# A change to a kernel

A Trainium2 kernel in raw Bass. Each change is traced through the code before it is run; then its result is given, and at the end why.

## The inputs

From the reference program:

~~~python
D_MODEL = 2048
BATCH = 1
SEQ = 256
DEPTH = 2
DEC_BATCH = 8
DEC_SEQ = 8
PAST_LEN = 2048
PAGE_SIZE = 128
N_A_LAYERS = DEPTH // 2
N_B_LAYERS = DEPTH - N_A_LAYERS
CONV_A_WIDTH = 31
FFN_CONV_WIDTH = 3
D_FF = ((8 * D_MODEL // 3 + 255) // 256) * 256
HEAD_DIM = 64
N_HEADS = D_MODEL // HEAD_DIM
N_KV_HEADS = max(1, N_HEADS // 8)
GROUP = N_HEADS // N_KV_HEADS
WINDOW = 128
BLOCK = WINDOW
DN_ALPHA = (2.0 * DEPTH) ** 0.25
DN_BETA = (8.0 * DEPTH) ** -0.25
LN_EPS = 1e-5
NEG_BIG = -1e30
kernel_name = 'yoco_conformer_swa_sink_decoder_step'
_drawn_inputs = setup_inputs
def setup_inputs(seed: int = 0) -> dict:
    key = jax.random.key(seed)
    ks = jax.random.split(key, 32)
    nrm = lambda k, shape, scale: jax.random.normal(k, shape, dtype=jnp.float32) * scale
    D, F, KVW = D_MODEL, D_FF, N_KV_HEADS * HEAD_DIM
    return {
        'x_prompt': nrm(ks[0], (BATCH, SEQ, D), 1.0),
        'x_sample': nrm(ks[1], (DEC_BATCH, DEC_SEQ, D), 1.0),
        'state_conv_a': nrm(ks[2], (N_A_LAYERS, DEC_BATCH, CONV_A_WIDTH - 1, D), 0.5),
        'state_ffn_conv': nrm(ks[3], (DEPTH, DEC_BATCH, FFN_CONV_WIDTH - 1, F), 1.0),
        'cache_k_win': nrm(ks[4], (DEC_BATCH, WINDOW, N_KV_HEADS, HEAD_DIM), 1.0),
        'cache_v_win': nrm(ks[5], (DEC_BATCH, WINDOW, N_KV_HEADS, HEAD_DIM), 1.0),
        'a_w_in': nrm(ks[6], (N_A_LAYERS, D, 2 * D), D ** -0.5),
        'a_b_in': nrm(ks[7], (N_A_LAYERS, 2 * D), 0.02),
        'a_w_dw': nrm(ks[8], (N_A_LAYERS, CONV_A_WIDTH, D), CONV_A_WIDTH ** -0.5),
        'a_b_dw': nrm(ks[9], (N_A_LAYERS, D), 0.02),
        'a_norm_g': 1.0 + nrm(ks[10], (N_A_LAYERS, D), 0.02),
        'a_norm_b': nrm(ks[11], (N_A_LAYERS, D), 0.02),
        'a_w_out': nrm(ks[12], (N_A_LAYERS, D, D), D ** -0.5 * DN_BETA),
        'a_b_out': nrm(ks[13], (N_A_LAYERS, D), 0.02),
        'w_kv': nrm(ks[14], (D, 2 * KVW), D ** -0.5),
        'b_w_q': nrm(ks[15], (N_B_LAYERS, D, N_HEADS * HEAD_DIM), D ** -0.5),
        'b_sinks': nrm(ks[16], (N_B_LAYERS, N_HEADS), 0.5),
        'b_w_o': nrm(ks[17], (N_B_LAYERS, N_HEADS * HEAD_DIM, D), (N_HEADS * HEAD_DIM) ** -0.5 * DN_BETA),
        'f_w_up': nrm(ks[18], (DEPTH, D, 2 * F), D ** -0.5),
        'f_w_dw': nrm(ks[19], (DEPTH, FFN_CONV_WIDTH, F), FFN_CONV_WIDTH ** -0.5),
        'f_b_dw': nrm(ks[20], (DEPTH, F), 0.02),
        'f_w_down': nrm(ks[21], (DEPTH, F, D), F ** -0.5 * DN_BETA),
        'ln_mix_g': 1.0 + nrm(ks[22], (DEPTH, D), 0.02),
        'ln_mix_b': nrm(ks[23], (DEPTH, D), 0.02),
        'ln_ffn_g': 1.0 + nrm(ks[24], (DEPTH, D), 0.02),
        'ln_ffn_b': nrm(ks[25], (DEPTH, D), 0.02),
    }
def setup_inputs(seed=0):
    import zlib
    import numpy as np
    out = dict(_drawn_inputs(seed))
    spreads = {}
    factors = {'a_b_dw': 5.772,
     'a_norm_g': 8.0,
     'a_norm_b': 8.0,
     'a_b_out': 3.623,
     'b_sinks': 4.59,
     'f_b_dw': 8.0}
    for name, (base, spread) in spreads.items():
        noise = np.random.default_rng([zlib.crc32(name.encode()), seed]).standard_normal(out[name].shape)
        drawn = base * np.exp(spread * noise) if base else spread * noise
        out[name] = __import__('jax').numpy.asarray(drawn.astype(out[name].dtype))
    for name, factor in factors.items():
        out[name] = (out[name] * factor).astype(out[name].dtype)
    return out
~~~

## The kernel

This version passes the check below. Parts that the changes do not touch are left out, as marked.

~~~python
from contextlib import ExitStack, nullcontext
from collections import namedtuple
import numpy as np
import concourse.bass as bass
from concourse import mybir
F32 = mybir.dt.float32
F32R = mybir.dt.float32r
ALU = mybir.AluOpType
ACT = mybir.ActivationFunctionType
AXX = mybir.AxisListType.X
P = 128
D = 2048
KD = D // P
SEQ = 256
NB, NQ = 8, 8
NS = NB * NQ
T = SEQ + NS
# ... lines 18 to 25 left out
NSEG = T // SEG
PSEG = SEQ // SEG
SEGW = HIST + SEG
HD = 64
NH = 32
WINDOW = 128
SKEYS = WINDOW + NQ
ALPHA = float((2.0 * LAYERS) ** 0.25)
EPS = 1e-5
QSCALE = float(HD ** -0.5)
BATCHES = [(0, 1), (1, 2), (2, 4), (4, 8), (8, 12), (12, 16)]
NBT = len(BATCHES)
POOL_TAPS = 12
POOL_ADDS = POOL_TAPS - 1
DVE_TAPS = CW - POOL_TAPS
MASKED = 1e35
TX = T + 2
DEFERRED = 7
LATE = [(0, 3), (3, 6), (6, 9), (9, 12), (12, 16)]
NLATE = len(LATE)
MID = [(0, 3), (3, 6), (6, 8), (8, 10), (10, 12), (12, 14), (14, 16)]
GQ = KD // 2
UNITS = 2
ROUNDS = 2 * NB // UNITS
Phase = namedtuple("Phase", "name base groups kt")
def phases():
    out, base = {}, 0
    order = [("w_in", 2 * KD, 8), ("w_out", KD, 8)]
    for l in range(LAYERS):
        if l == 1:
            order += [("w_kv", 4, 8), ("w_q", KD, 8), ("w_o0", KD, 4), ("w_o1", KD, 4)]
        for h in range(2):
            order += [(f"up{l}{h}", 2 * HALF, 8), (f"down{l}{h}", KD, HALF // 2)]
    for name, groups, kt in order:
        out[name] = Phase(name, base, groups, kt)
        base += groups
    return out
PARAMS = [("b_in", (2 * KD, 1)), ("w_dw", (KD, CW)), ("b_dw", (KD, 1)), ("norm_g", (KD, 1)), ("norm_b", (KD, 1)),
          ("b_out", (KD, 1)), ("f_w_dw", (LAYERS * KF, FW)), ("f_b_dw", (LAYERS * KF, 1)),
          ("mix_g", (LAYERS * KD, 1)), ("mix_b", (LAYERS * KD, 1)), ("ffn_g", (LAYERS * KD, 1)),
          ("ffn_b", (LAYERS * KD, 1)), ("sinks", (NH, 1)), ("sinks_s", (2, 1))]
CONSTS = [("ident", (P,)), ("ones_mean", (P,)), ("ones_tile", (P,)), ("dist", (3, P)), ("dist_s", (SKEYS + WINDOW,)),
          ("negslope", (NH, 1)), ("negslope_s", (2, 1)), ("eps", (1,)), ("own_rows", (UNITS,))]
def columns(table):
    at, out = 0, {}
    for name, shape in table:
        n = int(np.prod(shape))
        out[name] = (at, n, shape)
        at += n
    return out, at
def trunk_kernel(nc, io):
    ph = phases()
    pcols, n_params = columns(PARAMS)
    ccols, n_consts = columns(CONSTS)
    with ExitStack() as ctx:
        def sb(name, shape, dt=F32):
            return ctx.enter_context(nc.sbuf_tensor(name, shape, dt))
        def sem(name):
            return ctx.enter_context(nc.semaphore(name))
        def bank(name):
            return ctx.enter_context(nc.psum_tensor(name, [P, 512], F32))
        xr = sb("xr", [P, KD, T])
        xhx = sb("xh", [P, KD, TX], F32R)
        xlx = sb("xl", [P, KD, TX], F32R)
        xh, xl = xhx[:, :, 0:T], xlx[:, :, 0:T]
        CHUNK = HALF // 2 * P
        w_raw = sb("w_raw", [P, 4, CHUNK])
        w_hi = sb("w_hi", [P, 4, CHUNK], F32R)
        w_lo = sb("w_lo", [P, 4, CHUNK], F32R)
        params = sb("params", [P, n_params])
        consts = sb("consts", [P, n_consts])
        work = sb("work", [P, 2, T])
        rows4 = sb("rows4", [P, 4, T])
        acc_sum, acc_sq, shift, rstd = (rows4[:, i, :] for i in range(4))
        probs_t = rows4[:, :, :].rearrange("p a b -> p (a b)")[:, 0:6 * P]
        ffn_in = sb("ffn_in", [P, KF, NB, FW - 1])
        ffn_out = sb("ffn_out", [P, KF, NB + 1, FW - 1])
        gate_s = sb("gate_s", [P, NB, FW - 1 + NQ])
        with nc.sbuf_tensor("conv_y", [P, KD, T], F32) as conv_y, \
# ... lines 105 to 112 stand in the diff
                nc.sbuf_tensor("v_p", [P, 2, 4 * HD], F32) as v_p, \
                nc.sbuf_tensor("v_n", [P, NB // UNITS, 4 * HD], F32) as v_n, \
                nc.sbuf_tensor("qo", [P, KD, T], F32) as qo, \
                nc.sbuf_tensor("q_st", [P, 2, SEQ], F32) as q_st, \
                nc.sbuf_tensor("q_s", [P, 2, NB, 8, NQ], F32) as q_s, \
                nc.sbuf_tensor("probs", [P, 2, 3, P], F32) as probs, \
                nc.sbuf_tensor("smx", [P, 6, 6], F32) as smx, \
                nc.sbuf_tensor("q_shift", [P, T], F32) as q_shift, \
                nc.sbuf_tensor("sinks_raw", [P, NH + 2, 1], F32) as sinks_raw, \
                nc.sbuf_tensor("q_cols", [P, 2], F32) as q_cols, \
                nc.sbuf_tensor("mrow", [P, T], F32) as mrow:
            pass
        with nc.sbuf_tensor("behind_h", [P, DEFERRED, 2, T], F32R), \
                nc.sbuf_tensor("ux", [P, 2, KD, TX], F32R) as ux:
            pass
        h_split = sb("h_split", [P, HALF, 2, T], F32R)
        hh, hl = h_split[:, :, 0, :], h_split[:, :, 1, :]
        uxh, uxl = ux[:, 0, :, :], ux[:, 1, :, :]
        unscaled = {1: (uxh, uxl, "mix", 0), 2: (xhx, xlx, "ffn", 0), 3: (uxh, uxl, "mix", 1)}
        acc = [bank("acc0"), bank("acc1")]
        sc = [bank("sc0"), bank("sc1")]
        pt = [bank("pt0"), bank("pt1")]
        ot = bank("ot")
        st = bank("st")
        def par(name):
            a, n, shape = pcols[name]
            return params[:, a:a + n].rearrange("p (i t) -> p i t", t=shape[1])
        def const(name):
            a, n, shape = ccols[name]
            v = consts[:, a:a + n]
            return v.rearrange("p (i t) -> p i t", t=shape[1]) if len(shape) == 2 else v
        ident, ones_mean, ones_tile = const("ident"), const("ones_mean"), const("ones_tile")
        v_t = work[:, :, :]
        probs_s = [ffn_out[:, :, :, :].rearrange("p a b c -> p (a b c)")[:, b * UNITS * SKEYS:(b + 1) * UNITS * SKEYS]
                   .rearrange("p (u k) -> p u k", u=UNITS) for b in range(2)]
        work_flat = work[:, :, :].rearrange("p a b -> p (a b)")
        s_probs_t, s_probs_tn = work_flat[:, 0:UNITS * P], work_flat[:, UNITS * P:2 * UNITS * P]
        s_negmax, s_rowsum, s_sinkexp = smx[:, 1, 4:6], smx[:, 2, 4:6], smx[:, 3, 4:6]
        s_denom, s_rdenom = smx[:, 4, 4:6], smx[:, 5, 4:6]
        rowmax, negmax = smx[:, 0, :], smx[:, 1, 0:4]
        rowsum, sinkexp = smx[:, 2, 0:4], smx[:, 3, 0:4]
        denom, rdenom = smx[:, 4, 0:4], smx[:, 5, 0:4]
        raw_loaded = [sem(f"raw_loaded{s}") for s in range(4)]
        hi_ready, lo_ready = sem("hi_ready"), sem("lo_ready")
        multiplied = sem("multiplied")
        bank_read = [sem("bank_read0"), sem("bank_read1")]
        x_loaded = [sem(f"x_loaded{b}") for b in range(NBT)]
        tables_loaded = sem("tables_loaded")
        rhs_hi_ready, rhs_ready = sem("rhs_hi_ready"), sem("rhs_ready")
        zero_ready = sem("zero_ready")
        hist_loaded, state_saved, useg_built = sem("hist_loaded"), sem("state_saved"), sem("useg_built")
        prod_ready, parts_joined = sem("prod_ready"), sem("parts_joined")
        products_summed, sum_taken = sem("products_summed"), sem("sum_taken")
        dve_taps, pool_taps, conv0_done = sem("dve_taps"), sem("pool_taps"), sem("conv0_done")
        shift_ready, shift_taken, shifted = sem("shift_ready"), sem("shift_taken"), sem("shifted")
        squared, square_added = sem("squared"), sem("square_added")
        sum_added, sq_added = sem("sum_added"), sem("sq_added")
        mean_taken = sem("mean_taken")
        mean_ready, mean_squared, moments_ready = sem("mean_ready"), sem("mean_squared"), sem("moments_ready")
        var_ready, std_ready, rstd_ready = sem("var_ready"), sem("std_ready"), sem("rstd_ready")
        centered, scaled, applied = sem("centered"), sem("scaled"), sem("applied")
        ffn_in_loaded, ffn_out_saved = sem("ffn_in_loaded"), sem("ffn_out_saved")
        gate_taken, taps_done, gelu_done = sem("gate_taken"), sem("taps_done"), sem("gelu_done")
        h_hi_ready, h_ready = sem("h_hi_ready"), sem("h_ready")
        cache_loaded, kv_saved = sem("cache_loaded"), sem("kv_saved")
        v_transposed, v_taken = sem("v_transposed"), sem("v_taken")
        new_keys_placed, q_ready = sem("new_keys_placed"), sem("q_ready")
        q_shift_ready, sinks_scaled, q_cols_taken = sem("q_shift_ready"), sem("sinks_scaled"), sem("q_cols_taken")
        scores_ready, scores_read, softmax_step = sem("scores_ready"), sem("scores_read"), sem("softmax_step")
        exp_done, probs_turned, probs_taken = sem("exp_done"), sem("probs_turned"), sem("probs_taken")
        out_ready, out_read = sem("out_ready"), sem("out_read")
        s_scores_ready, s_scores_read, s_step = sem("s_scores_ready"), sem("s_scores_read"), sem("s_step")
        s_exp_done, s_turned, s_taken = sem("s_exp_done"), sem("s_turned"), sem("s_taken")
        s_out_ready, s_out_read = sem("s_out_ready"), sem("s_out_read")
        att_hi_ready, att_ready = sem("att_hi_ready"), sem("att_ready")
        last_applied, y_saved = sem("last_applied"), sem("y_saved")
        ux_hi_ready, ux_ready, rows_ready = sem("ux_hi_ready"), sem("ux_ready"), sem("rows_ready")
        fix_step, gate_fixed = sem("fix_step"), sem("gate_fixed")
        mid_fix, mid_scaled, mid_shifted, mid_applied = (sem(f"mid_{n}") for n in ("fix", "scaled", "shifted", "applied"))
        late_scaled, late_shifted = sem("late_scaled"), sem("late_shifted")
        late_applied, late_hi_ready, late_ready = sem("late_applied"), sem("late_hi_ready"), sem("late_ready")
        def chunk(p, ip, par_, j):
            return 2 * p.base + 4 * ip + 2 * par_ + j
        def splits(p, ip, par_, j):
            if p.base == 0 and isinstance(ip, int) and ip == 0:
                return 2 * j + par_ + 1
            return chunk(p, ip, par_, j) + 1
        def group_done(p, ip, par_):
            return chunk(p, ip, par_, 0) + 2
        def bank_count(p, ip):
            return p.base // 2 + ip + 1
        RHS_X, RHS_CONV = 0, NBT
        ATT = [(slice(0, 2), slice(0, SEQ)), (slice(2, GQ), slice(0, SEQ)), (slice(0, GQ), slice(SEQ, T)),
               (slice(GQ, KD), slice(0, T))]
        def s_bank(h):
            return sc[0] if h > ROUNDS // 2 and h % 2 else st
        def cached(u):
            return slice(NQ * u, NQ * u + WINDOW)
        def new_keys(u):
            return slice(WINDOW * (1 - u), WINDOW * (1 - u) + NQ)
        def own(v):
            return v.rearrange("p a (i u) k -> p a i u k", u=UNITS)
        def s_units(h):
            a, first = h // (ROUNDS // 2), UNITS * (h % (ROUNDS // 2))
            return a, [first + u for u in range(UNITS)]
        def over_tiles(row, n):
            return bass.AP(row.tensor, row.offset, [row.ap[0], [0, n], [1, T]])
        order = list(ph.values())
        after = {a.name: b for a, b in zip(order, order[1:])}
        block = ctx.enter_context(nc.Block())
        @block.sync
        def _(sp):
            def load(p, ip, par_, wait=True, chunks=(0, 1)):
                for j in chunks:
                    slot, n = 2 * par_ + j, p.kt * P
                    if wait:
                        sp.wait_ge(lo_ready, splits(p, ip - 1, par_, j) if p.base == 0 and isinstance(ip, int)
                                   else chunk(p, ip, par_, j) - 3)
                    sp.dma_start(w_raw[:, slot, 0:n], io[p.name][2 * ip + par_, :, j * n:(j + 1) * n]
                                 ).then_inc(raw_loaded[slot], 16)
            for p in order:
                first = 0
                if p.base == 0:
                    def load_x(b):
                        lo, hi = BATCHES[b]
                        sp.dma_start(xr[:, lo:hi, :], io["x"][:, lo:hi, :]).then_inc(x_loaded[b], 16)
                    load(p, 0, 0, wait=False, chunks=(0,))
                    load_x(0)
                    load(p, 0, 1, wait=False, chunks=(0,))
                    for b in range(1, NBT - 2):
                        load_x(b)
                    load(p, 0, 0, wait=False, chunks=(1,))
                    load_x(NBT - 2)
                    load(p, 0, 1, wait=False, chunks=(1,))
                    load_x(NBT - 1)
                    first = 2
                    load(p, 1, 0)
                    sp.dma_start(params[:, :], io["params"]).then_inc(tables_loaded, 16)
                    sp.dma_start(consts[:, :], io["consts"]).then_inc(tables_loaded, 16)
                    sp.dma_start(hist[:, 0, :, :], io["conv_state"][:, 0]).then_inc(hist_loaded, 16)
                    load(p, 1, 1)
                    sp.dma_start(hist[:, 1:KD, :, :], io["conv_state"][:, 1:KD]).then_inc(hist_loaded, 16)
                with sp.Fori(first, p.groups // 2) as ip:
                    load(p, ip, 0)
                    load(p, ip, 1)
            for lo, hi in BATCHES[2:]:
                lo = 0 if lo == 2 else lo
                if hi < KD:
                    sp.wait_ge(applied, KD + hi)
                else:
                    sp.wait_ge(last_applied, hi - lo)
                sp.dma_start(io["y"][:, lo:hi, :], xr[:, lo:hi, :]).then_inc(y_saved, 16)
            sp.wait_ge(y_saved, 16 * (NBT - 2))
        @block.gpsimd
        def _(pool):
            def conv_taps(i):
                for n in range(1, POOL_TAPS):
                    pool.wait_ge(prod_ready, POOL_TAPS * i + n + 1)
                    if n > 1:
                        pool.wait_ge(pool_taps, POOL_ADDS * i + n - 1)
                    pool.tensor_tensor(prods[:, n, :], prods[:, n, :], prods[:, n - 1, :], ALU.add
                                       ).then_inc(pool_taps, 1)
            conv_taps(0)
            pool.dma_start(ffn_in[:, :, :, :], io["ffn_state"][0]).then_inc(ffn_in_loaded, 16)
            pool.dma_start(io["kc_out"], io["k_cache"][:, NQ:WINDOW, :]).then_inc(kv_saved, 16)
            pool.dma_start(io["vc_out"], io["v_cache"][:, NQ:WINDOW, :]).then_inc(kv_saved, 16)
            with pool.Fori(1, KD - 1) as i:
                conv_taps(i)
            pool.wait_ge(h_ready, KF)
            pool.dma_start(io["ffn_state_out"][0], ffn_out[:, :, :, :]).then_inc(ffn_out_saved, 16)
            pool.dma_start(ffn_in[:, :, :, :], io["ffn_state"][1]).then_inc(ffn_in_loaded, 16)
            pool.wait_ge(multiplied, 2 * ph["w_kv"].base)
            for u in range(UNITS):
                pool.dma_start(own(kc_t[:, :, :, :])[:, :, :, u, cached(u)], own(io["k_cache_t"])[:, :, :, u, :]
                               ).then_inc(cache_loaded, 16)
            pool.dma_start(v_c[:, :, :], io["v_cache"].rearrange("n k c -> k n c")).then_inc(cache_loaded, 16)
            pool.wait_ge(bank_read[0], bank_count(ph["w_kv"], 1))
            pool.wait_ge(bank_read[1], bank_count(ph["w_kv"], 1))
# ... lines 291 to 298 left out
        def _(pe):
# ... lines 300 to 306 left out
                    if rhs_wait is not None:
                        pe.wait_ge(rhs_wait[0], rhs_wait[1] + k + 1)
                    wh, wl = w_hi[:, slot, i * P:(i + 1) * P], w_lo[:, slot, i * P:(i + 1) * P]
                    out = acc[par_][:, 0:width]
                    first, last = k == 0, k == 2 * p.kt - 1
                    pe.matmul(out, wh, hi[:, k, 0:width], start=first, stop=False)
                    pe.matmul(out, wh, lo[:, k, 0:width], start=False, stop=False)
                    mm = pe.matmul(out, wl, hi[:, k, 0:width], start=False, stop=last)
                mm.then_inc(multiplied, 1)
            def project_group(p, ip, par_, hi, lo, rhs_wait=None, width=T):
                for j in range(2):
                    project_chunk(p, ip, par_, j, hi, lo, rhs_wait, width)
            def project_first_pair(p, hi, lo, event):
                for par_ in range(2):
                    if p.base:
                        pe.wait_ge(bank_read[par_], bank_count(p, 0) - 1)
                for b, (first, end) in enumerate(BATCHES):
                    pe.wait_ge(rhs_ready, event + b + 1)
                    for par_ in range(2):
                        for k in range(first, end):
                            j, i = k // p.kt, k % p.kt
                            if i == 0:
                                pe.wait_ge(lo_ready, splits(p, 0, par_, j))
                            slot = 2 * par_ + j
                            wh, wl = w_hi[:, slot, i * P:(i + 1) * P], w_lo[:, slot, i * P:(i + 1) * P]
                            out = acc[par_][:, 0:T]
                            pe.matmul(out, wh, hi[:, k, :], start=(k == 0), stop=False)
                            pe.matmul(out, wh, lo[:, k, :], start=False, stop=False)
                            mm = pe.matmul(out, wl, hi[:, k, :], start=False, stop=(k == KD - 1))
                            if i == p.kt - 1:
                                n = {(0, 0): 1, (1, 0): 0, (0, 1): 2, (1, 1): 1}[(par_, j)]
                                if n:
                                    mm.then_inc(multiplied, n)
            def project_pairs(p, hi, lo, last=None, first=1):
                with pe.Fori(first, p.groups // 2 - (last is not None)) as ip:
                    project_group(p, ip, 0, hi, lo)
                    project_group(p, ip, 1, hi, lo)
                if last is not None:
                    ip = p.groups // 2 - 1
                    project_group(p, ip, 0, hi, lo)
                    project_chunk(p, ip, 1, 0, hi, lo)
                    last()
                    project_chunk(p, ip, 1, 1, hi, lo)
            def project(p, hi, lo, rhs_wait):
                project_group(p, 0, 0, hi, lo, rhs_wait)
                project_group(p, 0, 1, hi, lo)
                project_pairs(p, hi, lo)
            def find_shift(p, n):
                pe.wait_ge(bank_read[0], bank_count(p, 0))
                pe.matmul(st[:, 0:T], ones_tile, xr[:, 0, :], start=True, stop=True).then_inc(shift_ready, 1)
            def project_residual(p, hi, lo, n, event=None, rhs_wait=None):
                if event is None:
                    project_group(p, 0, 0, hi, lo, rhs_wait)
                    project_group(p, 0, 1, hi, lo)
                else:
                    project_first_pair(p, hi, lo, event)
                find_shift(p, n)
                def sum_moments():
                    pe.wait_ge(sum_added, (KD - 2) * n)
                    pe.wait_ge(shift_taken, n)
                    pe.matmul(st[:, 0:T], ones_mean, acc_sum, start=True, stop=False)
                    pe.wait_ge(sq_added, (KD - 2) * n)
                    pe.matmul(ot[:, 0:T], ones_mean, acc_sq, start=True, stop=False)
                project_pairs(p, hi, lo, last=sum_moments)
                if n == 4:
                    finish_moments(p, n)
            def finish_moments(p, n):
                pe.wait_ge(bank_read[1], bank_count(p, p.groups // 2 - 1))
                pe.matmul(st[:, 0:T], ones_mean, xr[:, KD - 1, :], start=False, stop=True).then_inc(mean_ready, 1)
                pe.wait_ge(squared, KD * (n + 1))
                pe.matmul(ot[:, 0:T], ones_mean, work[:, 1, :], start=False, stop=True).then_inc(moments_ready, 1)
            p = ph["w_in"]
            def add_moments(i, between=None):
                first, last = isinstance(i, int) and i == 0, isinstance(i, int) and i == KD - 1
                pe.wait_ge(shifted, i + 1)
                mm = pe.matmul(st[:, 0:T], ones_mean, conv_y[:, i, :], start=first, stop=last)
                if last:
                    mm.then_inc(mean_ready, 1)
                if between:
                    between()
# ... lines 387 to 392 stand in the diff
            project_chunk(p, 2, 0, 0, xh, xl)
            pe.wait_ge(tables_loaded, 32)
            pe.wait_ge(conv0_done, 1)
            pe.matmul(pt[1][:, 0:T], ones_tile, conv_y[:, 0, :], start=True, stop=True).then_inc(shift_ready, 1)
            project_chunk(p, 2, 0, 1, xh, xl)
            project_group(p, 2, 1, xh, xl)
            add_moments(0)
            with pe.Fori(3, KD) as ip:
                project_group(p, ip, 0, xh, xl)
                project_group(p, ip, 1, xh, xl)
                add_moments(ip - 2)
            def sum_products():
                for n in range(POOL_TAPS):
                    pe.wait_ge(prod_ready, POOL_TAPS * (KD - 1) + n + 1)
                    pe.matmul(pt[0][:, 0:T], ident, prods[:, n, :], start=(n == 0),
# ... lines 408 to 413 stand in the diff
                    up, down = ph[f"up{l}{h}"], ph[f"down{l}{h}"]
                    if h == 0:
                        project_chunk(up, 0, 0, 0, uxh, uxl, rhs_wait=(ux_ready, KD * 2 * l), width=TX)
                        finish_moments(before, 2 * l + 1)
                        project_chunk(up, 0, 0, 1, uxh, uxl, rhs_wait=(ux_ready, KD * 2 * l), width=TX)
                        project_group(up, 0, 1, uxh, uxl, width=TX)
                        with pe.Fori(1, DEFERRED) as ip:
                            project_group(up, ip, 0, uxh, uxl, width=TX)
                            project_group(up, ip, 1, uxh, uxl, width=TX)
                        pe.wait_ge(late_ready, NLATE * (l + 1))
                        project_pairs(up, xh, xl, first=DEFERRED)
                        project(down, hh, hl, (h_ready, KF * l))
                    else:
                        project(up, xh, xl, None)
                        project_residual(down, hh, hl, 2 * l + 2, rhs_wait=(h_ready, KF * l + HALF))
            ffn(0, ph["w_out"])
            p = ph["w_kv"]
            project_chunk(p, 0, 0, 0, xhx, xlx, rhs_wait=(ux_ready, KD), width=TX)
            finish_moments(ph["down01"], 2)
            project_chunk(p, 0, 0, 1, xhx, xlx, rhs_wait=(ux_ready, KD), width=TX)
            project_group(p, 0, 1, xhx, xlx, width=TX)
            project_group(p, 1, 0, xhx, xlx, width=TX)
            project_group(p, 1, 1, xhx, xlx, width=TX)
            p = ph["w_q"]
            def turn_v():
                pe.wait_ge(bank_read[0], bank_count(ph["w_kv"], 1))
                pe.wait_ge(bank_read[1], bank_count(ph["w_kv"], 1))
                for b in range(2):
                    for a in range(2):
                        pe.transpose(pt[0][:, b * 256 + a * P:b * 256 + (a + 1) * P],
                                     v_t[:, a, b * P:(b + 1) * P], ident)
                rows = UNITS * NQ
                for m in range(NB // UNITS):
                    dst, at = [pt[1], ot][m // 2], (m % 2) * 256
                    for a in range(2):
                        tr = pe.transpose(dst[0:rows, at + a * P:at + (a + 1) * P],
                                          v_t[:, a, SEQ + m * rows:SEQ + (m + 1) * rows], ident)
                tr.then_inc(v_transposed, 1)
            def scores(pair, par_, a, first=False):
                t = 2 * pair + par_
                pe.wait_ge(q_ready, t + 1)
                if not first:
                    pe.wait_ge(scores_read, 2 * t)
                for r in range(2):
                    rows = slice(HD * r, HD * r + HD)
                    pe.matmul(sc[r][:, 0:P], q_st[rows, par_, 0:P], k_t[rows, a, 0:P], start=True, stop=True)
                    pe.matmul(sc[r][:, P:3 * P], q_st[rows, par_, P:2 * P], k_t[rows, a, 0:2 * P],
                              start=True, stop=True).then_inc(scores_ready, 1)
            def turn_probs(pair, par_, first=False):
                t = 2 * pair + par_
                if first:
                    pe.wait_ge(v_taken, 1)
                pe.wait_ge(softmax_step, 10 * t + 10)
                for r in range(2):
                    for c in range(3):
                        tr = pe.transpose(pt[r][:, c * P:(c + 1) * P], probs[:, r, c, :], ident)
                tr.then_inc(probs_turned, 1)
            def weigh_values(pair, par_, a, first=False):
                t = 2 * pair + par_
                pe.wait_ge(probs_taken, t + 1)
                if not first:
                    pe.wait_ge(out_read, t)
                rows = [slice(HD * r, HD * r + HD) for r in range(2)]
                head = [slice((2 * a + r) * HD, (2 * a + r + 1) * HD) for r in range(2)]
                for r in range(2):
                    pe.matmul(ot[rows[r], 0:2 * P], v_p[:, 0, head[r]], probs_t[:, 3 * r * P:(3 * r + 2) * P],
                              start=True, stop=False)
                for r in range(2):
                    mm = pe.matmul(ot[rows[r], P:2 * P], v_p[:, 1, head[r]], probs_t[:, (3 * r + 2) * P:(3 * r + 3) * P],
                                   start=False, stop=True)
                mm.then_inc(out_ready, 1)
            def sample_scores(h):
                a, batch = s_units(h)
                bank = s_bank(h)
                if h % (ROUNDS // 2) == 0:
                    for par_ in range(2):
                        pe.wait_ge(bank_read[par_], bank_count(ph["w_q"], (a + 1) * KD // 4 - 1))
                if h == 0:
                    pe.wait_ge(cache_loaded, 48)
                    pe.wait_ge(new_keys_placed, UNITS)
# ... lines 494 to 587 left out
        def _(act):
# ... lines 589 to 618 left out
            def unscaled_hi(n, k):
                hi, _, name, l = unscaled[n]
                act.activation(hi[:, k, 0:T], xr[:, k, :], ACT.Identity, scale=par(name + "_g")[:, k + KD * l, :]
                               ).then_inc(ux_hi_ready, 1)
            def unscaled_columns(n):
                hi, _, name, l = unscaled[n]
# ... lines 625 to 650 left out
            act.wait_ge(zero_ready, 2)
# ... lines 652 to 666 left out
            act.wait_ge(zero_ready, 1)
# ... lines 668 to 671 left out
            def glu(i, end, first=False):
# ... lines 673 to 679 left out
                if not first:
                    act.wait_ge(dve_taps, DVE_TAPS * i)
                    act.wait_ge(prod_ready, POOL_TAPS * i)
# ... lines 683 to 692 left out
                for n in range(POOL_TAPS):
                    tap = DVE_TAPS + n
                    if not first and n < POOL_TAPS - 1:
# ... lines 696 to 698 left out
                    act.activation(prods[:, n, :].rearrange("p (s q) -> p s q", q=SEG), u_seg[:, :, tap:tap + SEG],
# ... lines 700 to 712 left out
            act.wait_ge(products_summed, POOL_TAPS)
            act.wait_ge(shifted, KD - 1)
            act.copy(prods[:, POOL_TAPS - 1, :], pt[0][:, 0:T]).then_inc(sum_taken, 1)
# ... lines 716 to 819 left out
            def take_probs(pair, par_):
# ... lines 821 to 824 left out
                act.copy(probs_t[:, 0:3 * P], pt[0][:, 0:3 * P])
                act.copy(probs_t[:, 3 * P:6 * P], pt[1][:, 0:3 * P]).then_inc(probs_taken, 1)
# ... lines 827 to 856 left out
            def find_q_shift(ip, par_):
# ... lines 858 to 861 left out
                act.activation(q_shift[:, :], mrow[:, :], ACT.Identity, bias=q_cols[:, 1:2], scale=q_cols[:, 0:1]
# ... lines 863 to 889 left out
            act.copy(v_p[:, :, :], pt[0][:, :].rearrange("p (b c) -> p b c", b=2))
            new = slice(0, UNITS * NQ)
            for d, src in enumerate([pt[1], ot]):
# ... lines 893 to 939 left out
        def _(dve):
# ... lines 941 to 964 left out
            def find_rstd(n):
# ... lines 966 to 971 left out
                dve.scalar_tensor_tensor(mrow[:, :] if n == 2 else shift, shift, -1.0, rstd, ALU.mult, ALU.mult
# ... lines 973 to 977 left out
                dve.scalar_tensor_tensor(lo[:, k, 0:T], xr[:, k, :], par(name + "_g")[:, k + KD * l, :],
                                         hi[:, k, 0:T].bitcast(F32), ALU.mult, ALU.subtract).then_inc(ux_ready, 1)
            def unscaled_columns(n):
                hi, lo, name, l = unscaled[n]
                for c, which in enumerate(("_g", "_b")):
                    dve.wait_ge(ux_hi_ready, (KD + 2) * (n - 1) + c + 1)
                    dve.tensor_tensor(lo[:, :, T + c:T + c + 1], par(name + which)[:, KD * l:KD * (l + 1), :],
                                      hi[:, :, T + c:T + c + 1], ALU.subtract)
            def late_rows(l, s):
                lo, hi = LATE[s]
                dve.tensor_tensor(xr[:, lo:hi, :], xr[:, lo:hi, :], over_tiles(rstd, hi - lo), ALU.mult
                                  ).then_inc(late_scaled, 1)
                dve.wait_ge(late_scaled, NLATE * l + s + 1)
                dve.tensor_tensor(xr[:, lo:hi, :], xr[:, lo:hi, :], over_tiles(shift, hi - lo), ALU.add
                                  ).then_inc(late_shifted, 1)
            def late_lo(l, s):
                lo, hi = LATE[s]
                dve.wait_ge(late_hi_ready, NLATE * l + s + 1)
                dve.tensor_tensor(xl[:, lo:hi, :], xr[:, lo:hi, :], xh[:, lo:hi, :], ALU.subtract
                                  ).then_inc(late_ready, 1)
            def fix_gate(l, i):
                steps = 4 * (DEFERRED * l + i)
                if KF * l + i:
                    dve.wait_ge(h_ready, KF * l + i)
                dve.tensor_tensor(work[:, 1, :], acc[0][:, 0:T], rstd, ALU.mult).then_inc(fix_step, 1)
                dve.wait_ge(fix_step, steps + 1)
                dve.scalar_tensor_tensor(acc[0][:, 0:T], shift, acc[0][:, T:T + 1], work[:, 1, :], ALU.mult, ALU.add
                                         ).then_inc(fix_step, 1)
                dve.wait_ge(fix_step, steps + 2)
                dve.tensor_scalar(acc[0][:, 0:T], acc[0][:, 0:T], acc[0][:, T + 1:T + 2], None, ALU.add
                                  ).then_inc(gate_fixed, 1)
            def fix_value(l, i):
                steps = 4 * (DEFERRED * l + i)
                dve.tensor_tensor(work[:, 1, :], acc[1][:, 0:T], rstd, ALU.mult).then_inc(fix_step, 1)
                dve.wait_ge(fix_step, steps + 3)
                dve.scalar_tensor_tensor(acc[1][:, 0:T], shift, acc[1][:, T:T + 1], work[:, 1, :], ALU.mult, ALU.add
                                         ).then_inc(fix_step, 1)
                dve.wait_ge(fix_step, steps + 4)
            def norm(n, src, nxt, rhs):
                m = n // 4
                def center(bt):
                    lo, hi = BATCHES[bt]
                    dve.tensor_tensor(src[:, lo:hi, :], src[:, lo:hi, :], over_tiles(shift, hi - lo),
                                      ALU.subtract).then_inc(centered, 1)
                dve.wait_ge(mean_taken, n + 1)
                center(0)
                dve.wait_ge(moments_ready, n + 1)
                dve.wait_ge(mean_squared, n + 1)
                dve.tensor_tensor(rstd, ot[:, 0:T], work[:, 0, :], ALU.subtract).then_inc(var_ready, 1)
                center(1)
                center(2)
                dve.wait_ge(std_ready, n + 1)
                dve.reciprocal(rstd, rstd).then_inc(rstd_ready, 1)
                dve.wait_ge(rstd_ready, n + 1)
                def scale(bt):
                    lo, hi = BATCHES[bt]
                    dve.wait_ge(centered, NBT * m + bt + 1)
                    dve.tensor_tensor(src[:, lo:hi, :], src[:, lo:hi, :], over_tiles(rstd, hi - lo),
                                      ALU.mult).then_inc(scaled, 1)
                def lo_part(bt):
                    if rhs is not None:
                        rhs_lo(rhs, bt, src)
                scale(0)
                scale(1)
                lo_part(0)
                scale(2)
                lo_part(1)
                for bt in range(3, NBT):
                    center(bt)
                    scale(bt)
                    if bt == 4 and nxt:
                        split_lo(nxt, 0, 1, chunks=(1,))
                    lo_part(bt - 1)
                lo_part(NBT - 1)
                if rhs is None:
                    lo, hi = BATCHES[-1]
                    dve.wait_ge(scaled, NBT * (m + 1))
                    for k in range(lo, hi):
                        at = k + KD * (LAYERS - 1)
                        dve.tensor_scalar(src[:, k, :], src[:, k, :], par("ffn_g")[:, at, :], par("ffn_b")[:, at, :],
# ... lines 1058 to 1063 stand in the diff
                if bt == 0:
                    split_lo(ph["w_in"], 0, 1, chunks=(0,))
                if bt == 3:
                    split_lo(ph["w_in"], 0, 0, chunks=(1,))
                if bt == 4:
                    split_lo(ph["w_in"], 0, 1, chunks=(1,))
            split_lo(ph["w_in"], 1, 0, chunks=(0,))
            dve.wait_ge(tables_loaded, 32)
            p = ph["w_in"]
            def gate(i):
                dve.wait_ge(bank_read[0], bank_count(p, i))
                dve.wait_ge(multiplied, group_done(p, i, 1))
                dve.scalar_tensor_tensor(u_pad[:, HIST:HIST + T], acc[1][:, 0:T], par("b_in")[:, i, :], work[:, 0, :],
                                         ALU.add, ALU.mult).then_inc(bank_read[1], 1)
            def conv_taps(i, first=False):
                dve.wait_ge(useg_built, i + 1)
                sums = [b[:, 0:T].rearrange("p (s q) -> p s q", q=SEG) for b in sc]
                w = par("w_dw")[:, i, :]
                steps = DVE_TAPS * i
                dve.tensor_scalar(sums[0], u_seg[:, :, 0:SEG], w[:, 0:1], par("b_dw")[:, i, :], ALU.mult, ALU.add
                                  ).then_inc(dve_taps, 1)
                if first:
                    dve.tensor_scalar(sums[1], u_seg[:, :, 1:1 + SEG], w[:, 1:2], None, ALU.mult).then_inc(dve_taps, 1)
                else:
                    dve.wait_ge(shifted, i)
                    tile_mean = pt[1][:, 0:T].rearrange("p (s q) -> p s q", q=SEG)
                    dve.scalar_tensor_tensor(sums[1], u_seg[:, :, 1:1 + SEG], w[:, 1:2], tile_mean,
                                             ALU.mult, ALU.subtract).then_inc(dve_taps, 1)
                for tap in range(2, DVE_TAPS):
                    dst = sums[tap % 2]
                    dve.wait_ge(dve_taps, steps + tap - 1)
                    dve.scalar_tensor_tensor(dst, u_seg[:, :, tap:tap + SEG], w[:, tap:tap + 1], dst,
                                             ALU.mult, ALU.add).then_inc(dve_taps, 1)
            def conv(i, end):
                split_next(p, i, 0, end)
                gate(i)
                if not end:
                    split_next(p, i, 1, end)
                join(i - 1)
                conv_taps(i)
            def join(i, done=shifted):
                dve.wait_ge(dve_taps, DVE_TAPS * (i + 1))
                if isinstance(i, int) and i == KD - 1:
                    dve.wait_ge(sum_taken, 1)
                else:
                    dve.wait_ge(pool_taps, POOL_ADDS * (i + 1))
                dve.tensor_tensor(conv_y[:, i, :], sc[0][:, 0:T], prods[:, POOL_TAPS - 1, :], ALU.add
                                  ).then_inc(parts_joined, 1)
                dve.wait_ge(parts_joined, i + 1)
                dve.tensor_tensor(conv_y[:, i, :], sc[1][:, 0:T], conv_y[:, i, :], ALU.add).then_inc(done, 1)
            split_next(p, 0, 0, False, chunks=(1,))
            gate(0)
            split_next(p, 0, 1, False)
            conv_taps(0, first=True)
            split_next(p, 1, 0, False)
            gate(1)
            join(0, conv0_done)
            split_next(p, 1, 1, False)
            dve.wait_ge(shift_ready, 1)
            dve.tensor_tensor(conv_y[:, 0, :], conv_y[:, 0, :], pt[1][:, 0:T], ALU.subtract).then_inc(shifted, 1)
            conv_taps(1)
            pairs(p, conv, first=2)
            join(KD - 1)
            split_next(p, KD - 1, 1, True, chunks=(0,))
            norm(0, conv_y, after[p.name], RHS_CONV)
            def add_projection(p, ip, par_, scale):
                k = 2 * ip + par_
                dve.wait_ge(multiplied, group_done(p, ip, par_))
                dve.scalar_tensor_tensor(xr[:, k, :], xr[:, k, :], scale, acc[par_][:, 0:T],
                                         ALU.mult, ALU.add).then_inc(bank_read[par_], 1)
            def residual(p, scale, n, side_by_side=True):
                late = n in unscaled
                if side_by_side:
                    split_next(p, 0, 0, False, chunks=(0,))
                add_projection(p, 0, 0, scale)
                split_next(p, 0, 0, False, chunks=(1,) if side_by_side else (0, 1))
                add_projection(p, 0, 1, scale)
                split_next(p, 0, 1, False)
                dve.wait_ge(shift_ready, n + 1)
# ... lines 1143 to 1255 left out
            def fix_bank(par_, steps):
                dve.tensor_tensor(acc[par_][:, 0:T], acc[par_][:, 0:T], rstd, ALU.mult).then_inc(mid_fix, 1)
                dve.wait_ge(mid_fix, steps + 1)
                dve.scalar_tensor_tensor(acc[par_][:, 0:T], mrow[:, :], acc[par_][:, T:T + 1], acc[par_][:, 0:T],
                                         ALU.mult, ALU.add).then_inc(mid_fix, 1)
                dve.wait_ge(mid_fix, steps + 2)
            def mid_rows(s):
# ... lines 1263 to 1266 left out
                dve.tensor_tensor(xr[:, lo:hi, :], xr[:, lo:hi, :], over_tiles(mrow[:, :], hi - lo), ALU.add
# ... lines 1268 to 1470 left out
    before = np.where(col >= row, WINDOW + row - col, MASKED)
# ... lines 1472 to 1547 left out
~~~

## The check

Each version is built for the chip and then run in the instruction-level simulator with its race detector on. The run must end, and the outputs must be finite and agree with the reference within bounds. A version can fail by a data race, a semaphore race, a deadlock, NaN or inf, wrong values, a read of memory that it has not written, or a refusal by the build. The simulator fills memory that was never written with NaN and refuses most reads of bytes that still belong to an earlier tile. The race detector takes semaphore waits and drains, with what follows from them, as order. Queue order serves between TensorE's matmuls and transposes, except in the row-tile case below; on another engine it does not order a compute instruction's write after an earlier compute instruction's read, whatever the distance. It also counts as data races, when nothing orders them, two engines on one PSUM bank and 32-partition quadrant, reads included; two matmuls from different row tiles of one tiling mode into one bank and quadrant; and two Pool instructions in which different Q7 cores both read or both write the same 16 partitions, the cores being counted from each operand's start partition. A wait on an engine's compute instruction covers its earlier compute instructions. Most reads of SBUF or PSUM bytes last written under another tensor's name are refused, padding included.

## Change 1, to the kernel above

~~~diff
--- before.py
+++ after.py
@@ -105,8 +105,10 @@
                 nc.sbuf_tensor("u_pad", [P, HIST + T], F32) as u_pad, \
                 nc.sbuf_tensor("u_seg", [P, NSEG, SEGW], F32) as u_seg, \
                 nc.sbuf_tensor("hist", [P, KD, NB, HIST], F32) as hist, \
-                nc.sbuf_tensor("prods", [P, POOL_TAPS, T], F32) as prods:
+                nc.sbuf_tensor("prods", [P, POOL_TAPS, T], F32) as prods, \
+                nc.sbuf_tensor("zero_rows", [P, T], F32) as zero_rows:
             pass
+        zeros = zero_rows[:, :]
         with nc.sbuf_tensor("k_t", [P, 2, T], F32) as k_t, \
                 nc.sbuf_tensor("kc_t", [P, 2, NB, SKEYS], F32) as kc_t, \
                 nc.sbuf_tensor("v_c", [P, NB, 4 * HD], F32) as v_c, \
@@ -387,6 +389,11 @@
                 pe.wait_ge(squared, i + 1)
                 pe.matmul(ot[:, 0:T], ones_mean, work[:, 1, :], start=first, stop=last).then_inc(
                     moments_ready if last else square_added, 1)
+            def keep_warm(n):
+                pe.wait_ge(zero_ready, 3)
+                for _ in range(n):
+                    pe.matmul(pt[1][:, 0:T], zeros[:, 0:P], zeros, start=True, stop=True)
+            keep_warm(5)
             project_first_pair(p, xh, xl, RHS_X)
             project_group(p, 1, 0, xh, xl)
             project_group(p, 1, 1, xh, xl)
@@ -408,6 +415,7 @@
                               stop=(n == POOL_TAPS - 1)).then_inc(products_summed, 1)
             add_moments(KD - 2, between=sum_products)
             add_moments(KD - 1)
+            keep_warm(9)
             project_residual(ph["w_out"], xh, xl, 1, event=RHS_CONV)
             def ffn(l, before):
                 for h in range(2):
@@ -1058,6 +1066,7 @@
                                           ALU.mult, ALU.add).then_inc(last_applied, 1)
             dve.memset(u_pad[:, 0:HIST], 0.0).then_inc(zero_ready, 1)
             dve.memset(shift, 0.0).then_inc(zero_ready, 1)
+            dve.memset(zeros, 0.0).then_inc(zero_ready, 1)
             split_lo(ph["w_in"], 0, 0, chunks=(0,))
             for bt in range(NBT):
                 rhs_lo(RHS_X, bt, xr)
~~~

### Trace

1. The hunks in order.
 - Allocation: `zero_rows` [P, T] F32 is added as the last tensor of the conv scope, with the view `zeros`.
 - PE, before the first pair: `keep_warm` is defined, and `keep_warm(5)` waits for `zero_ready` 3 and runs five matmuls into `pt[1][:, 0:T]`.
 - PE, after `add_moments(KD - 1)`: `keep_warm(9)` does the same nine times.
 - DVE: a third memset, on `zeros`, increments `zero_ready`.

2. Space, in bytes per partition. KF = 5632/128 = 44 and HALF = 22.
 - Fixed tensors: xr 20480, xh and xl 41216, three weight buffers 67584, params 1106·4 = 4424, consts 1069·4 = 4276, work 2560, rows4 5120, ffn_in 2816, ffn_out 3168, gate_s 320. Sum 151964.
 - Conv scope: SEG is left out. If it is 8, matching NQ, u_seg is 40·38·4 = 6080. Then 20480 + 1400 + 6080 + 15360 + 15360 = 58680, and 59960 with `zero_rows`.
 - Other scopes: attention 58144; `behind_h` plus `ux` 17920 + 41216 = 59136; h_split 56320.
 - The peak moves from 211100 to 211924. The Trainium skill's SBUF page gives 224 KiB less 16 KiB of descriptor scratch, about 212,800. That leaves about 900 bytes, more than small rounding of odd-sized tensors (1400, 4424, 4276) takes. It fits on these figures.

3. Which later tensors share the new bytes? `zero_rows` lies at about 58680..59960 from the scope's start. h_split ends at 56320 and attention's last tensor, mrow, at about 58144. Only `ux` reaches in, to 59136: the tail of its low half, k = 15, including columns T and T+1. So the low-part writes of unscaled norm 1 follow the last read of `zeros` on the same bytes.

4. Can that DVE write meet the reads in `keep_warm(9)`? `keep_warm(9)` stands before the w_out projection on PE. `residual` for w_out starts with `add_projection(p, 0, 0, scale)`, whose `dve.wait_ge(multiplied, group_done(p, ip, par_))` needs a PE increment issued after the nine matmuls. That wait covers earlier PE instructions. The call of `unscaled_columns(1)` is in omitted lines. The printed `late = n in unscaled` places the late handling in `residual`, after that wait if in its remaining lines. The full-row low parts use xr after the residual additions. Nothing printed puts a `ux` write earlier.

5. Are zeros written before the first read, under their own name? `dve.memset(zeros, 0.0)` is third of three memsets, and PE waits for 3. The memsets precede `split_lo` and wait on nothing, so PE's early wait finishes. `ux` does not exist as data by `keep_warm(9)`; the name last written is still `zero_rows`.

6. Semaphore `zero_ready`: ACT waits for 2 and later for 1, PE for 3. The printed increments are all DVE's, in one queue, and the new one comes last. Values 1 and 2 therefore still mean u_pad and shift; no older wait can be met by the new increment early.

7. `pt[1]` at the first call: no consumer is active. The next PE user is the `ones_tile` matmul with `start=True`, which overwrites. PE writes complete in issue order, and all use the full 128 rows, so no row tiles differ.

8. `pt[1]` at the second call: DVE reads it as `tile_mean` in `conv_taps(i)` for i = 1..15, and once in the subtraction for conv_y[0]. That subtraction gives `shifted` = 1, and join(1) through join(15) give 2 through 16. The last read is in `conv_taps(15)`, before `join(KD - 1)` on DVE. PE's `add_moments(15)` runs `pe.wait_ge(shifted, 16)` ahead of `keep_warm(9)`. Thus the bank is released: a trip i = 7 reads while PE is far from the call, and the last read is covered by 16.

9. Another reader of the bank meanwhile? Norm 0 on DVE reads `ot` and work; ACT's sum copy uses `pt[0]`, a different bank. The next printed `pt[1]` user is `turn_v`, much later on PE. The tile mean is not needed after conv 15, so the zeros change no result. `st` and `ot` accumulation groups are in other banks and keep their bits.

10. Operand legality: stationary [128, 128] and moving [128, 320], both fp32 in SBUF, output 320 fp32, 1280 bytes of one 2 KiB bank. `multiplied`, `bank_read` and moment counts receive nothing.

11. Forecast: a pass. The riskiest new access is `keep_warm(9)` overwriting `pt[1]`, closed by `pe.wait_ge(shifted, i + 1)` at 16. The remaining doubt is the thin SBUF margin and the unseen placement of the `ux` column writes.

Verdict before the run: it passes the check (chance of passing: 85 in 100).

### Result

The version passed the check. It also gave the right result on a Trainium2 chip.

## Why change 1 passed

A near version read memory that it had not written, or went out of bounds:

~~~text
RuntimeError: Attempt to read data for sbuf tensor mrow (id: 37) accessed memory that's potentially conflicting with
  - prods (line 108, 
~~~

From that version to this one:

~~~diff
--- before.py
+++ after.py
@@ -106,6 +106,8 @@
                 nc.sbuf_tensor("u_seg", [P, NSEG, SEGW], F32) as u_seg, \
                 nc.sbuf_tensor("hist", [P, KD, NB, HIST], F32) as hist, \
-                nc.sbuf_tensor("prods", [P, POOL_TAPS, T], F32) as prods:
+                nc.sbuf_tensor("prods", [P, POOL_TAPS, T], F32) as prods, \
+                nc.sbuf_tensor("zero_rows", [P, T], F32) as zero_rows:
             pass
+        zeros = zero_rows[:, :]
         with nc.sbuf_tensor("k_t", [P, 2, T], F32) as k_t, \
                 nc.sbuf_tensor("kc_t", [P, 2, NB, SKEYS], F32) as kc_t, \
@@ -207,5 +209,4 @@
         def s_bank(h):
             return sc[0] if h > ROUNDS // 2 and h % 2 else st
-        zeros = mrow[:, :]
         def cached(u):
             return slice(NQ * u, NQ * u + WINDOW)
~~~

The easiest place to break is the second call. `keep_warm(9)` runs after the whole convolution, so the zeros must outlive it. The first call can use bytes that the convolution needs later; the second cannot.

The near version had `zeros = mrow[:, :]`. `mrow` belongs to the attention group, which is laid over the convolution's tensors. Counted from the groups' common start, `mrow` covers about bytes 56864 to 58144, small rounding aside. With SEG taken as 8 (its line is left out), `prods` covers about 43320 to 58680. `act.activation(prods[:, n, :]...)` therefore overwrites the zeros. The message says that a read of `mrow` met bytes belonging to `prods`; it names no instruction, but the reader is likely `keep_warm(9)`, since `prods` is unwritten at `keep_warm(5)`. The deciding rule, from the check and the message, is that most reads of SBUF or PSUM bytes last written under another tensor's name are refused.

Here `zero_rows` is opened inside the same `with` as `prods`, `hist` and `u_seg`, so none of them shares its bytes. `dve.memset(zeros, 0.0).then_inc(zero_ready, 1)` writes it once, and `pe.wait_ge(zero_ready, 3)` orders the reads after it.

The overwritten bank `pt[1]` is free by then: its last `tile_mean` read precedes the join that brings `shifted` to 16, which `add_moments(KD - 1)` awaits before `keep_warm(9)`.

The trace in hindsight. The forecast was right. Steps 3 and 5 decided it: the zeros keep their own bytes, under their own name, until the second call. Step 8 closes the bank, and its counts hold.

Step 4 is false in "starts with `add_projection(p, 0, 0, scale)`": by default `side_by_side` is true and `split_next(p, 0, 0, False, chunks=(0,))` comes first. The order argued there still stands, because the printed projection waits on `multiplied`.

The space sums recount to 151964, 59960 and 211924, with about 900 bytes left. Steps 2 and 3 rest on SEG = 8, a guess from a left-out line; step 4 also leaves the `ux` column calls unseen. The pass settles that the tensors fit, and that the checker finds no race between the `ux` writes and the reads of `zeros`.

To carry over. When constant data is added for reads at several points in a kernel with overlaid tensors, check that its bytes are not written under another tensor's name before the last read, not just before the first.
